# Forget-gate bias moved from broadcast tiles into the score matmul, with a shared causal mask tile and double-buffered key operands

A Trainium2 kernel in raw Bass, reviewed for correctness before it was run.

## The reference

~~~python
import math
import jax, jax.numpy as jnp
from jax import lax
import numpy as np
D_MODEL = 1024
BATCH = 1
SEQ = 512
DEPTH = 2
N_MIXERS = 2
N_HEADS = 16
HEAD_DIM = D_MODEL // N_HEADS
ATTN_WIDTH = N_HEADS * HEAD_DIM
Q_BLOCK = 128
CONV_WIDTH = D_MODEL
CONV_TAPS = 3
PLE_DIM = 256
N_ATTN_LAYERS = (DEPTH + 1) // 2
N_CONV_LAYERS = DEPTH // 2
ATTN_IN_COLS = 4 * ATTN_WIDTH + N_HEADS
CONV_IN_COLS = 4 * CONV_WIDTH
RMS_EPS = 1e-6
kernel_name = "fox_shortconv_interleaved_hybrid"
def rmsnorm(x, g):
    xf = x.astype(jnp.float32)
    y = xf * lax.rsqrt(jnp.mean(xf * xf, axis=-1, keepdims=True) + RMS_EPS)
    return (y * g.astype(jnp.float32)).astype(x.dtype)
def fox_attention(q, k, v, log_f):
    b, s, h, dh = q.shape
    nb = s // Q_BLOCK
    scale = 1.0 / math.sqrt(dh)
    c = jnp.cumsum(log_f, axis=1)
    c_keys = jnp.transpose(c, (0, 2, 1))
    q_blocks = jnp.transpose(q.reshape(b, nb, Q_BLOCK, h, dh), (1, 0, 2, 3, 4))
    c_blocks = jnp.transpose(c.reshape(b, nb, Q_BLOCK, h), (1, 0, 3, 2))
    starts = jnp.arange(nb, dtype=jnp.int32) * Q_BLOCK
    k_pos = jnp.arange(s, dtype=jnp.int32)
    def one_block(args):
        qi, ci, start = args
        logits = jnp.einsum('bqhd,bkhd->bhqk', qi, k).astype(jnp.float32) * scale
        logits = logits + ci[..., :, None] - c_keys[:, :, None, :]
        q_pos = start + jnp.arange(Q_BLOCK, dtype=jnp.int32)
        causal = k_pos[None, :] <= q_pos[:, None]
        logits = jnp.where(causal[None, None], logits, -jnp.inf)
        probs = jax.nn.softmax(logits, axis=-1)
        return jnp.einsum('bhqk,bkhd->bqhd', probs.astype(v.dtype), v)
    out = lax.map(one_block, (q_blocks, c_blocks, starts))
    return jnp.transpose(out, (1, 0, 2, 3, 4)).reshape(b, s, h, dh)
def fox_mixer(h, w_in, b_f, w_out):
    b, s, _ = h.shape
    proj = h @ w_in
    q = proj[..., 0 * ATTN_WIDTH:1 * ATTN_WIDTH].reshape(b, s, N_HEADS, HEAD_DIM)
    k = proj[..., 1 * ATTN_WIDTH:2 * ATTN_WIDTH].reshape(b, s, N_HEADS, HEAD_DIM)
    v = proj[..., 2 * ATTN_WIDTH:3 * ATTN_WIDTH].reshape(b, s, N_HEADS, HEAD_DIM)
    z = proj[..., 3 * ATTN_WIDTH:4 * ATTN_WIDTH]
    f_logit = proj[..., 4 * ATTN_WIDTH:].astype(jnp.float32) + b_f.astype(jnp.float32)
    log_f = jax.nn.log_sigmoid(f_logit)
    o = fox_attention(q, k, v, log_f).reshape(b, s, ATTN_WIDTH)
    return (o * jax.nn.silu(z)) @ w_out
def causal_depthwise_conv(u, w):
    s = u.shape[1]
    u_pad = jnp.pad(u, ((0, 0), (CONV_TAPS - 1, 0), (0, 0)))
    y = u_pad[:, 0:s] * w[0]
    for tap in range(1, CONV_TAPS):
        y = y + u_pad[:, tap:tap + s] * w[tap]
    return y
def conv_mixer(h, w_in, conv_w, w_out):
    proj = h @ w_in
    gate_b = proj[..., 0 * CONV_WIDTH:1 * CONV_WIDTH]
    gate_c = proj[..., 1 * CONV_WIDTH:2 * CONV_WIDTH]
    h_in = proj[..., 2 * CONV_WIDTH:3 * CONV_WIDTH]
    z = proj[..., 3 * CONV_WIDTH:4 * CONV_WIDTH]
    y = gate_b * causal_depthwise_conv(gate_c * h_in, conv_w)
    return (y * jax.nn.silu(z)) @ w_out
def setup_inputs(seed: int = 0) -> dict:
    key = jax.random.key(seed)
    ks = jax.random.split(key, 16)
    f32 = jnp.float32
    d = D_MODEL
    x = jax.random.normal(ks[0], (BATCH, SEQ, d), f32)
    p = jax.random.normal(ks[1], (DEPTH, BATCH, SEQ, PLE_DIM), f32)
    attn_w_in = jax.random.normal(ks[2], (N_ATTN_LAYERS, d, ATTN_IN_COLS), f32) * d ** -0.5
    attn_b_f = jax.random.uniform(ks[3], (N_ATTN_LAYERS, N_HEADS), f32, 1.0, 4.0)
    attn_w_out = jax.random.normal(ks[4], (N_ATTN_LAYERS, ATTN_WIDTH, d), f32) * ATTN_WIDTH ** -0.5
    conv_w_in = jax.random.normal(ks[5], (N_CONV_LAYERS, d, CONV_IN_COLS), f32) * d ** -0.5
    conv_kernel = jax.random.normal(ks[6], (N_CONV_LAYERS, CONV_TAPS, CONV_WIDTH), f32) * CONV_TAPS ** -0.5
    conv_w_out = jax.random.normal(ks[7], (N_CONV_LAYERS, CONV_WIDTH, d), f32) * CONV_WIDTH ** -0.5
    norm_pre = 1.0 + 0.05 * jax.random.normal(ks[8], (DEPTH, d), f32)
    norm_post = 1.0 + 0.05 * jax.random.normal(ks[9], (DEPTH, d), f32)
    pe_norm = 1.0 + 0.05 * jax.random.normal(ks[10], (DEPTH, d), f32)
    pe_w_gate = jax.random.normal(ks[11], (DEPTH, d, d), f32) * d ** -0.5
    pe_w_proj = jax.random.normal(ks[12], (DEPTH, PLE_DIM, d), f32) * PLE_DIM ** -0.5
    return {"x": x, "p": p,
            "attn_w_in": attn_w_in, "attn_b_f": attn_b_f, "attn_w_out": attn_w_out,
            "conv_w_in": conv_w_in, "conv_kernel": conv_kernel, "conv_w_out": conv_w_out,
            "norm_pre": norm_pre, "norm_post": norm_post,
            "pe_norm": pe_norm, "pe_w_gate": pe_w_gate, "pe_w_proj": pe_w_proj}
def reference(x, p, attn_w_in, attn_b_f, attn_w_out, conv_w_in, conv_kernel, conv_w_out,
              norm_pre, norm_post, pe_norm, pe_w_gate, pe_w_proj):
    for i in range(DEPTH):
        h = rmsnorm(x, norm_pre[i])
        j = i // N_MIXERS
        if i % N_MIXERS == 0:
            y = fox_mixer(h, attn_w_in[j], attn_b_f[j], attn_w_out[j])
        else:
            y = conv_mixer(h, conv_w_in[j], conv_kernel[j], conv_w_out[j])
        x = x + rmsnorm(y, norm_post[i])
        gate = jax.nn.sigmoid(rmsnorm(x, pe_norm[i]) @ pe_w_gate[i])
        x = x + gate * (p[i] @ pe_w_proj[i])
    return x
_drawn_inputs = setup_inputs
def setup_inputs(seed=0):
    import zlib
    import numpy as np
    out = dict(_drawn_inputs(seed))
    spreads = {}
    factors = {'pe_norm': 5.23}
    for name, (base, spread) in spreads.items():
        noise = np.random.default_rng([zlib.crc32(name.encode()), seed]).standard_normal(out[name].shape)
        drawn = base * np.exp(spread * noise) if base else spread * noise
        out[name] = __import__('jax').numpy.asarray(drawn.astype(out[name].dtype))
    for name, factor in factors.items():
        out[name] = (out[name] * factor).astype(out[name].dtype)
    return out
~~~

## The kernel before

This version passed the check below.

Parts that the change does not touch are left out, as marked.

~~~python
from contextlib import ExitStack
import numpy as np
import concourse.bass as bass
from concourse import mybir
F32 = mybir.dt.float32
F32R = mybir.dt.float32r
ALU = mybir.AluOpType
ACT = mybir.ActivationFunctionType
P = 128
SEQ = 512
D = 1024
KT = D // P
TT = SEQ // P
HEADS = 16
DH = D // HEADS
PAIRS = HEADS // 2
PLE = 256
PLE_KT = PLE // P
TAPS = 3
EPS = 1e-6
MASKED = -1e30
RING = 4
RAW = 2
LOGIT_BUFS = 4
PT_STEP = (TT - 1) * P
PLE_STEPS = KT // 2
WIDE = 2
STEP_QKVZ = 0
TAIL_STEPS = 2 * (KT - 1) + PLE_STEPS
STEP_OUT = [STEP_QKVZ + 4 * PAIRS, STEP_QKVZ + 4 * PAIRS + TAIL_STEPS + 4 * KT]
STEP_PLE = [s + KT - 1 for s in STEP_OUT]
STEP_GATE = [s + PLE_STEPS for s in STEP_PLE]
STEP_CONV = STEP_OUT[0] + TAIL_STEPS
SLOT_QKVZ = 0
SLOT_OUT = [SLOT_QKVZ + 4 * PAIRS, SLOT_QKVZ + 4 * PAIRS + 6 * KT]
SLOT_GATE = [s + KT for s in SLOT_OUT]
SLOT_CONV = SLOT_GATE[0] + KT
SLOTS = SLOT_GATE[1] + KT
PLE_AFTER = [6, 8]
F_PART = 32
TR_BANKS = 3
SUM_IN_PSUM = 3
USE_V = 0
USE_T = -8
ACT_H = [0, 3 * KT]
ACT_U = [KT, 4 * KT]
ACT_G = [2 * KT, 5 * KT]
SCORE_AT = {0: 0, 1: 1, 2: 2, 3: 3, 6: 4, 7: 5, 8: 6, 9: 7}
TRANSPOSE_AT = {3: 0, 4: 1, 5: 2, 6: 3, 9: 4, 10: 5, 11: 6, 12: 7}
PV_AT = {8: 0, 13: 1}
SUM_AT = {9: 0, 14: 1}
WEIGHTS_AT = 2
V_AT = 14
GROUPS = 16
PLE_COPY_AT = {1: [0], 2: [1], 3: [3]}
PLE_COPY_BEHIND = {2: [2]}
P_AT = 4
NORM_AFTER = KT - 3
SUMS = {1: [0], 3: [2, 1], 5: [4]}
MEANS = {3: 3, 5: 4}
TURN_0_WEIGHTS = {5: [0], 8: [1], 14: [2, 3]}
WARM = 11
LO_TILES = 2
def wait(eng, sem, count):
    if not isinstance(count, int) or count > 0:
        eng.wait_ge(sem, count)
def stream(slot):
    return slot + sum(slot > s + after for s in SLOT_OUT for after in PLE_AFTER)
def ple_stream(l, k):
    return stream(SLOT_OUT[l] + PLE_AFTER[k]) + 1
def tile_step(first, m):
    return first + m - (m > WIDE)
def trunk(nc, xT_in, pT_in, weights, f_in, b_f_in, pre_in, post_in, pe_in, taps_in, outT):
    negc_dram = nc.dram_tensor("negc_scratch", [HEADS, SEQ], F32).ap()
    ctx = ExitStack()
    with ctx:
        def sb(name, shape, dt=F32, at=ctx):
            return at.enter_context(nc.sbuf_tensor(name, shape, dt))
        def sem(name):
            return ctx.enter_context(nc.semaphore(name))
        xT = sb("xT", [P, KT, SEQ])
        act_hi = [sb(f"act{i}_hi", [P, KT, SEQ], F32R) for i in range(2)]
        act_lo = [sb(f"act{i}_lo", [P, KT, SEQ], F32R) for i in range(2)]
        w_raw = [sb(f"w_raw{i}", [P, KT, P]) for i in range(RAW)]
        w_hi = [sb(f"w_hi{i}", [P, KT, P], F32R) for i in range(RING)]
        w_lo = [sb(f"w_lo{i}", [P, KT, P], F32R) for i in range(RING)]
        ident = sb("ident", [P, P])
        future = sb("future", [P, P])
        mean_f = sb("mean_f", [P, P])
        g_pre = sb("g_pre", [P, 2, KT])
        g_post = sb("g_post", [P, 2, KT])
        g_pe = sb("g_pe", [P, 2, KT])
        taps = sb("taps", [P, TAPS, KT])
        rs = sb("rs", [P, SEQ])
        b_f = sb("b_f", [HEADS, 1])
        gap = sb("gap", [P, LOGIT_BUFS])
        nmax = sb("nmax", [P, LOGIT_BUFS])
# ... lines 98 to 102 left out
        ln_ms = sb("ln_ms", [P, SEQ], at=norms)
        f_part = ExitStack()
        f_raw = sb("f_raw", [P, KT, F_PART], at=f_part)
        f_w = sb("f_w", [P, KT, 2 * F_PART], F32R, f_part)
        f_min = sb("f_min", [HEADS, SEQ], at=f_part)
        f_half = sb("f_half", [HEADS, SEQ], at=f_part)
        f_x = [sb(f"f_x{i}", [HEADS, SEQ], at=f_part) for i in range(2)]
        f_abs = sb("f_abs", [HEADS, SEQ], at=f_part)
        f_ln = sb("f_ln", [HEADS, SEQ], at=f_part)
        f_negc = f_abs
        x_sq = [sb(f"x_sq{k}", [P, SEQ], at=f_part) for k in range(KT)]
        f_part.close()
        late = ExitStack()
        conv = ExitStack()
        cv_c = sb("cv_c", [P, SEQ], at=conv)
        cv_w = sb("cv_w", [P, TAPS - 1 + SEQ], at=conv)
        cv_y = [sb(f"cv_y{i}", [P, SEQ], at=conv) for i in range(2)]
        cv_z = sb("cv_z", [P, SEQ], at=conv)
        cv_t = sb("cv_t", [P, SEQ], at=conv)
# ... lines 122 to 139 left out
        o_half = sb("o_half", [P, SEQ], at=attn)
        o_u = sb("o_u", [P, SEQ], at=attn)
        v_st = sb("v_st", [P, TT, 4 * DH], F32R, attn)
        scaled = [sb(f"scaled{i}", [P, SEQ], at=attn) for i in range(2)]
        z_tanh = sb("z_tanh", [P, SEQ], at=attn)
        z_silu = sb("z_silu", [P, SEQ], at=attn)
        q_hi = [[sb(f"q_hi{b}{h}", [P, SEQ], F32R, attn) for h in range(2)] for b in range(2)]
        q_lo = [[sb(f"q_lo{b}{h}", [P, SEQ], F32R, attn) for h in range(2)] for b in range(2)]
        k_st = [[sb(f"k_st{b}{h}", [P, SEQ], F32R, attn) for h in range(2)] for b in range(2)]
        bias = [sb(f"bias{h}", [P, TT, SEQ], at=attn) for h in range(2)]
        attn.close()
        ps_pj = [ctx.enter_context(nc.psum_tensor(f"ps_pj{i}", [P, SEQ], F32)) for i in range(2)]
        ps_sc = [ctx.enter_context(nc.psum_tensor(f"ps_sc{i}", [P, SEQ], F32)) for i in range(2)]
        ps_tr = [ctx.enter_context(nc.psum_tensor(f"ps_tr{i}", [P, SEQ], F32)) for i in range(TR_BANKS)]
        ps_o = ctx.enter_context(nc.psum_tensor("ps_o", [P, SEQ], F32))
        ps_wide = ps_tr[2]
        ps_ple = [ps_sc[0], ps_sc[1], ps_tr[0], ps_tr[1]]
        x_loaded = [sem(f"x_loaded{k}") for k in range(KT)]
        f_loaded = sem("f_loaded")
# ... lines 159 to 173 left out
        tr_free = [sem(f"tr_free{i}") for i in range(TR_BANKS)]
        consts = sem("consts")
        x_sq_act = sem("x_sq_act")
        x_sum = sem("x_sum")
        act_hi_done = sem("act_hi_done")
        act_ready = sem("act_ready")
        f_chain = sem("f_chain")
        f_act = sem("f_act")
        negc_stored = sem("negc_stored")
        bias_loaded = [sem(f"bias_loaded{h}") for h in range(2)]
        bias_ready = [sem(f"bias_ready{h}") for h in range(2)]
        q_hi_done = sem("q_hi_done")
        q_lo_done = sem("q_lo_done")
        k_hi_done = sem("k_hi_done")
        qk_ready = sem("qk_ready")
        v_hi_done = sem("v_hi_done")
        z_tanh_done = sem("z_tanh_done")
        sc_done = sem("sc_done")
        logit_ready = sem("logit_ready")
        exp_done = sem("exp_done")
# ... lines 194 to 217 left out
        block = ctx.enter_context(nc.Block())
        def count(c, per, m0, jj):
            return c + per * m0 + 2 * per * jj
        def halved(c, per, m0, jj):
# ... lines 222 to 234 left out
        def causal(pt, i):
            part = pt[:, i * P:i * P + PT_STEP * (i + 1)]
            return part.rearrange("p (k c) -> p k c", c=PT_STEP)[:, :, 0:P]
        @block.sync
        def _(sp):
            def load_slot(slot, place):
                wait(sp, w_ready, slot - RAW + 1)
                src = weights[bass.ds(slot, 1), :, :].rearrange("o p (k c) -> p (o k) c", c=P)
                sp.dma_start(w_raw[place % RAW][:], src).then_inc(w_loaded[place % RAW], 16)
            def load_bias(a, h):
                wait(sp, logit_ready, 8 * a - 8 + 4 * h + 4)
                for i in range(TT):
                    n = (i + 1) * P
                    row = negc_dram[bass.ds(2 * a + h, 1), 0:n]
                    sp.dma_start(bias[h][:, i, 0:n], row.to_broadcast([P, n])).then_inc(bias_loaded[h], 16)
            for k in range(KT):
                sp.dma_start(xT[:, k, :], xT_in[k]).then_inc(x_loaded[k], 16)
                if k == 0:
                    sp.dma_start(g_pre[:], pre_in).then_inc(g_loaded[0], 16)
                    sp.dma_start(f_raw[:], f_in).then_inc(f_loaded, 16)
            sp.dma_start(b_f[:], b_f_in).then_inc(g_loaded[1], 16)
            for slot in range(4):
                load_slot(slot, slot)
            sp.wait_ge(f_chain, 1)
            sp.dma_start(negc_dram, f_negc[:]).then_inc(negc_stored, 16)
            sp.wait_ge(negc_stored, 16)
            load_slot(4, 4)
            load_bias(0, 0)
            load_slot(5, 5)
            load_slot(6, 6)
            load_bias(0, 1)
            sp.dma_start(g_post[:], post_in).then_inc(g_loaded[2], 16)
            sp.dma_start(g_pe[:], pe_in).then_inc(g_loaded[3], 16)
            sp.dma_start(taps[:], taps_in).then_inc(g_loaded[4], 16)
            for slot in range(7, 10):
                load_slot(slot, slot)
            def turn(m):
                load_bias(m, 0)
                load_slot(6 + 4 * m, 6)
                load_slot(7 + 4 * m, 7)
                load_bias(m, 1)
                load_slot(8 + 4 * m, 8)
                load_slot(9 + 4 * m, 9)
            with sp.Fori(1, PAIRS) as m:
                turn(m)
            after = stream(SLOT_CONV) + RAW
            for slot in range(6 + 4 * PAIRS, after):
                load_slot(slot, slot)
                if slot == 7 + 4 * PAIRS:
                    sp.wait_ge(act_ready, ACT_U[0] + KT)
                    sp.dma_start(p_in[:], pT_in[0]).then_inc(p_loaded, 16)
            with sp.Fori(0, KT) as m:
                for j in range(4):
                    load_slot(4 * m + after + j, after + j)
            sp.wait_ge(p_ready, 1)
            sp.dma_start(p_in[:], pT_in[1]).then_inc(p_loaded, 16)
            for slot in range(after + 4 * KT, stream(SLOTS)):
                load_slot(slot, slot)
            for m in range(KT):
                for i, tokens in enumerate(parts(1, m)):
                    sp.wait_ge(x_new, 3 * KT + m + i + 1)
                    sp.dma_start(outT[m, :, tokens], xT[:, m, tokens]).then_inc(stored, 16)
            sp.wait_ge(stored, 16 * (KT + 1))
        @block.gpsimd
        def _(pool):
            nc.gpsimd.memset(ident[:], 0.0).then_inc(consts, 1)
            pool.wait_ge(consts, 1)
            nc.gpsimd.affine_select(out=ident[:], in_=ident[:], compare_op=ALU.not_equal, fill=1.0, base=0,
                                    pattern=[[-1, P]], channel_multiplier=1).then_inc(consts, 1)
            nc.gpsimd.memset(mean_f[:], 1.0 / D).then_inc(consts, 1)
            nc.gpsimd.memset(future[:], 0.0).then_inc(consts, 1)
            pool.wait_ge(consts, 4)
            nc.gpsimd.affine_select(out=future[:], in_=future[:], compare_op=ALU.is_ge, fill=MASKED, base=0,
                                    pattern=[[-1, P]], channel_multiplier=1).then_inc(consts, 1)
            pool.wait_ge(consts, 5)
            def weight_lo(slot, place):
                pool.wait_ge(w_hi_done, slot + stream(place) - place + 1)
                if place in [slot + 4 for slot in SLOT_GATE]:
                    pool.wait_ge(w_ready, stream(place))
                for k in range(0, KT, LO_TILES):
                    tiles = slice(k, k + LO_TILES)
                    last = nc.gpsimd.tensor_tensor(w_lo[place % RING][:, tiles], w_raw[stream(place) % RAW][:, tiles],
                                                   w_hi[place % RING][:, tiles], ALU.subtract)
                last.then_inc(w_ready, 1)
            def mask(a, h):
                pool.wait_ge(bias_loaded[h], 64 * a + 64)
                for i in range(TT):
                    diagonal = bias[h][:, i, i * P:(i + 1) * P]
                    nc.gpsimd.tensor_tensor(diagonal, diagonal, future[:], ALU.add).then_inc(bias_ready[h], 1)
            def turn(m):
                weight_lo(3 + 4 * m, 3)
                weight_lo(4 + 4 * m, 4)
                mask(m, 0)
                weight_lo(5 + 4 * m, 5)
                weight_lo(6 + 4 * m, 6)
                mask(m, 1)
            pool.wait_ge(f_hi_done, 1)
            nc.gpsimd.tensor_tensor(f_w[:, :, F_PART:2 * F_PART], f_raw[:], f_w[:, :, 0:F_PART], ALU.subtract
                                    ).then_inc(f_ready, 1)
            pool.wait_ge(act_ready, KT)
            for slot in range(3):
                weight_lo(slot, slot)
            with pool.Fori(0, PAIRS) as m:
                turn(m)
            weight_lo(SLOT_OUT[0] + 3, SLOT_OUT[0] + 3)
            def add_square(n):
                if n % KT > 0:
                    pool.wait_ge(sq_ready, n - n // KT)
                    pool.wait_ge(acc_done, n)
                    nc.gpsimd.tensor_tensor(acc[:], acc[:], sq[n % 2][:], ALU.add).then_inc(acc_done, 1)
            for l in range(2):
                for m in range(KT):
# ... lines 347 to 356 left out
        def _(act):
# ... lines 358 to 381 left out
            def norm_scale(n, out, power=-0.5):
                act.wait_ge(ms_done, n + 1)
                nc.scalar.activation(ln_ms[:], ps_o[:], ACT.Ln, bias=EPS).then_inc(ln_done, 1)
                act.wait_ge(ln_done, n + 1)
                nc.scalar.activation(out, ln_ms[:], ACT.Exp, scale=power).then_inc(rs_ready, 1)
            def norm_keep():
                nc.scalar.activation(rs[:], ln_ms[:], ACT.Exp, scale=-0.5).then_inc(rs_kept, 1)
            act.wait_ge(f_done, 1)
            nc.scalar.copy(f_half[:], ps_sc[0][F_PART:F_PART + HEADS, :]).then_inc(f_half_done, 1)
            norm_scale(0, rs[:])
            weight_hi(1, 1)
            act.wait_ge(g_loaded[1], 16)
            act.wait_ge(f_scaled, 1)
            nc.scalar.activation(f_abs[:], f_x[1][:], ACT.Abs, bias=b_f[:]).then_inc(f_act, 1)
            act.wait_ge(f_act, 1)
            nc.scalar.activation(f_ln[:], f_abs[:], ACT.Exp, scale=-1.0).then_inc(f_act, 1)
            act.wait_ge(f_act, 2)
            nc.scalar.activation(f_ln[:], f_ln[:], ACT.Ln, bias=1.0).then_inc(f_act, 1)
            nc.scalar.preload_act_table(ACT.Tanh)
            weight_hi(2, 2)
            def score_exp(u, m0, jj):
                act.wait_ge(logit_ready, count(u + 1 - 8, 8, m0, jj))
                b, n = u % LOGIT_BUFS, (u % TT + 1) * P
                nc.scalar.activation(logit[b][:, 0:n], logit[b][:, 0:n], ACT.Exp, scale=-1.0, bias=nmax[:, b:b + 1],
                                     accum_out=rsum[:, b:b + 1]).then_inc(exp_done, 1)
            def pt_round(u, m0, jj):
                n = USE_T + 9 * m0 + u
                act.wait_ge(tr_done, count(USE_T + u + 1, 9, m0, jj))
                if u % TT == 0:
                    wait(act, pv_done, count(u // TT - 2, 2, m0, jj))
                i = u % TT
                nc.scalar.copy(causal(pt_hi, i), ps_tr[n % TR_BANKS][:, 0:(i + 1) * P].rearrange("p (k c) -> p k c", c=P)
                               ).then_inc(pt_hi_done, 1)
            def head_half(h, m0, jj):
                act.wait_ge(pv_done, count(h - 1, 2, m0, jj))
                wait(act, o_free, count(h + 1 - 4, 2, m0, jj))
                own, other = slice(h * DH, h * DH + DH), slice(DH - h * DH, 2 * DH - h * DH)
                nc.scalar.copy(o_half[own, :], ps_o[other, :]).then_inc(o_half_done, 1)
            def turn(m0, jj, project, attend):
                m = m0 + 2 * jj
                b = m0 % 2
                s = STEP_QKVZ + 4 * m0
                for g in range(GROUPS):
# ... lines 425 to 432 left out
                    if g in (4, 5) and project:
                        h = g - 4
                        act.wait_ge(pj_free[s % 2], halved(STEP_QKVZ, 4, m0, jj) + 1)
                        for r in range(2):
                            last = nc.scalar.copy(q_hi[b][h][r * DH:r * DH + DH, :], scaled[0][h * DH:h * DH + DH, :])
                        last.then_inc(q_hi_done, 1)
                    if g == 8 and project:
                        act.wait_ge(pj_free[(s + 1) % 2], halved(STEP_QKVZ + 1, 4, m0, jj) + 1)
                        for h in range(2):
                            own = slice(h * DH, h * DH + DH)
                            last = nc.scalar.copy(k_st[b][h][own, :], scaled[1][own, :])
                        last.then_inc(k_hi_done, 1)
                    if g == WEIGHTS_AT and not project:
                        weight_hi(SLOT_OUT[0] + 3, SLOT_OUT[0] + 3)
# ... lines 447 to 472 left out
            def square(n, src):
# ... lines 474 to 479 left out
                else:
                    wait(act, acc_done, n - 1)
                    nc.scalar.activation(sq[n % 2][:], src, ACT.Square).then_inc(sq_ready, 1)
            for l in range(2):
# ... lines 484 to 487 left out
                for m in range(KT):
# ... lines 489 to 499 left out
                    if m != WIDE:
                        last.then_inc(pj_free[s % 2], 1)
                    if m < KT - 1:
                        weight_hi(SLOT_OUT[l] + m + 4, SLOT_OUT[l] + m + 4)
# ... lines 504 to 524 left out
                def gate_copy(m):
                    wait(act, g_scaled, (WIDE + 1) * l)
                    s = STEP_GATE[l] + m
                    act.wait_ge(pj_done, s + 1)
# ... lines 529 to 568 left out
                            weight_hi(4 * m + slot, slot)
                        sz = STEP_CONV + 3
                        act.wait_ge(pj_free[sz % 2], sz // 2 + 1 + 2 * m)
                        nc.scalar.activation(cv_t[:], cv_z[:], ACT.Tanh, scale=0.5).then_inc(cz_tanh, 1)
                        act.wait_ge(cv_self, 6 * m + 6)
                        nc.scalar.copy(act_hi[0][:, bass.ds(m, 1), :], cv_z[:].rearrange("p (o c) -> p o c", o=1)
                                       ).then_inc(act_hi_done, 1)
        @block.vector
        def _(dve):
            added = 0
            for k in range(KT):
                dve.wait_ge(act_hi_done, k + 1)
                nc.vector.scalar_tensor_tensor(act_lo[0][:, k, :], xT[:, k, :], g_pre[:, 0, k:k + 1],
                                               act_hi[0][:, k, :], ALU.mult, ALU.subtract
                                               ).then_inc(act_ready, 1)
                for other in SUMS.get(k, []):
                    dve.wait_ge(x_sq_act, k + 1)
                    wait(dve, x_sum, added)
                    nc.vector.tensor_tensor(x_sq[k][:], x_sq[other][:], x_sq[k][:], ALU.add).then_inc(x_sum, 1)
                    added += 1
            dve.wait_ge(f_half_done, 1)
            nc.vector.tensor_tensor(f_x[0][:], ps_sc[0][0:HEADS, :], f_half[:], ALU.add).then_inc(f_sum, 1)
            dve.wait_ge(rs_ready, 1)
            dve.wait_ge(f_sum, 1)
            nc.vector.tensor_tensor(f_x[1][:], f_x[0][:], rs[0:HEADS, :], ALU.mult).then_inc(f_scaled, 1)
            dve.wait_ge(g_loaded[1], 16)
            dve.wait_ge(f_scaled, 1)
            nc.vector.tensor_scalar(f_min[:], f_x[1][:], b_f[:], 0.0, ALU.add, ALU.min).then_inc(f_floor, 1)
            dve.wait_ge(f_floor, 1)
            dve.wait_ge(f_act, 3)
            nc.vector.tensor_tensor_scan(f_negc[:], f_ln[:], f_min[:], 0.0, ALU.add, ALU.subtract).then_inc(f_chain, 1)
            def score_logits(u, m0, jj):
                h, i, b, n = u // TT, u % TT, u % LOGIT_BUFS, (u % TT + 1) * P
                dve.wait_ge(sc_done, count(u + 1 - 8, 8, m0, jj))
                if i == 0:
                    dve.wait_ge(bias_ready[h], count(0, 4, m0, jj))
                if u >= LOGIT_BUFS:
                    dve.wait_ge(tr_done, count(USE_T + u - 4 + 1, 9, m0, jj))
                else:
                    wait(dve, tr_done, count(USE_T - 9 + u + 4 + 1, 9, m0, jj))
                nc.vector.memset(gap[:, b:b + 1], 0.0)
                nc.vector.tensor_tensor_reduce(out=logit[b][:, 0:n], in0=ps_sc[u % 2][:, 0:n], in1=bias[h][:, i, 0:n],
                                               scale=-1.0, scalar=3e38, op0=ALU.add, op1=ALU.min,
                                               accum_out=nmax[:, b:b + 1]).then_inc(logit_ready, 1)
            def normalise(u, m0, jj):
                b, n = u % LOGIT_BUFS, (u % TT + 1) * P
                dve.wait_ge(exp_done, count(u + 1 - 8, 8, m0, jj))
                nc.vector.reciprocal(rrec[:, b:b + 1], rsum[:, b:b + 1]).then_inc(rec_done, 1)
                dve.wait_ge(rec_done, count(u + 1 - 8, 8, m0, jj))
                nc.vector.tensor_scalar(logit[b][:, 0:n], logit[b][:, 0:n], rrec[:, b:b + 1], None, ALU.mult
                                        ).then_inc(prob_ready, 1)
            def pt_rest(u, m0, jj):
                n, i = USE_T + 9 * m0 + u, u % TT
                dve.wait_ge(pt_hi_done, count(u + 1 - 8, 8, m0, jj))
                nc.vector.tensor_tensor(causal(pt_lo, i), ps_tr[n % TR_BANKS][:, 0:(i + 1) * P].rearrange("p (k c) -> p k c", c=P),
                                        causal(pt_hi, i), ALU.subtract).then_inc(tr_free[n % TR_BANKS], 1)
            def head_sum(h, m0, jj):
                dve.wait_ge(o_half_done, count(h - 1, 2, m0, jj))
                own = slice(h * DH, h * DH + DH)
                nc.vector.tensor_tensor(o_u[own, :], ps_o[own, :], o_half[own, :], ALU.add).then_inc(o_free, 1)
            def turn(m0, jj, project, attend):
                m = m0 + 2 * jj
                b = m0 % 2
                s = STEP_QKVZ + 4 * m0
                def scale(j):
                    bank = (s + j) % 2
                    dve.wait_ge(pj_done, count(STEP_QKVZ + j + 1, 4, m0, jj))
                    nc.vector.scalar_tensor_tensor(scaled[j % 2][:], ps_pj[bank][:], DH ** -0.5 if j == 0 else 1.0,
                                                   rs[:], ALU.mult, ALU.mult).then_inc(pj_free[bank], 1)
                for g in range(GROUPS):
# ... lines 639 to 650 left out
                        normalise(SCORE_AT[g - 1], m0, jj)
                    if attend and g in TRANSPOSE_AT:
                        pt_rest(TRANSPOSE_AT[g], m0, jj)
                    if g == 2 and attend:
                        dve.wait_ge(z_tanh_done, m)
                        nc.vector.scalar_tensor_tensor(z_silu[:], z_tanh[:], 1.0, scaled[1][:], ALU.add, ALU.mult)
                    if g in (5, 6) and project:
                        h = g - 5
                        dve.wait_ge(q_hi_done, count(h + 1, 2, m0, jj))
                        for r in range(2):
                            part = slice(h * DH, h * DH + DH)
                            last = nc.vector.tensor_tensor(q_lo[b][h][r * DH:r * DH + DH, :], scaled[0][part, :],
                                                           q_hi[b][h][part, :], ALU.subtract)
                        if h == 1:
                            last.then_inc(q_lo_done, 1)
                    if g in (9, 10) and project:
                        h = g - 9
                        dve.wait_ge(k_hi_done, m + 1)
                        own, other = slice(h * DH, h * DH + DH), slice(DH - h * DH, 2 * DH - h * DH)
                        last = nc.vector.tensor_tensor(k_st[b][h][other, :], scaled[1][own, :],
                                                       k_st[b][h][own, :], ALU.subtract)
                        if h == 1:
                            last.then_inc(qk_ready, 1)
                    if attend and g - 1 in SUM_AT:
                        head_sum(SUM_AT[g - 1], m0, jj)
                    if attend and g == GROUPS - 1:
                        dve.wait_ge(o_free, count(0, 2, m0, jj))
                        nc.vector.scalar_tensor_tensor(o_u[:], o_u[:], 0.5, z_silu[:], ALU.mult, ALU.mult
                                                       ).then_inc(u_ready, 1)
                    if g == GROUPS - 1 and project:
# ... lines 681 to 684 left out
                        for h in range(2):
                            last = nc.vector.tensor_tensor(dst[:, :, h, 1 - h, :], src[:, :, h, :],
                                                           dst[:, :, h, h, :], ALU.subtract)
                        last.then_inc(tr_free[n % TR_BANKS], 1)
                    if attend and g == GROUPS - 1:
                        dve.wait_ge(act_hi_done, m + KT)
                        tile = bass.ds(m - 1, 1)
                        nc.vector.tensor_tensor(act_lo[1][:, tile, :], o_u[:].rearrange("p (o c) -> p o c", o=1),
                                                act_hi[1][:, tile, :], ALU.subtract).then_inc(act_ready, 1)
            turn(0, 0, True, False)
            turn(1, 0, True, True)
# ... lines 696 to 700 left out
            def add_square(n):
                if n % KT > 0:
# ... lines 703 to 705 left out
                    out = acc if n % KT == KT - 1 else total
                    nc.vector.tensor_tensor(out[:], total[:], sq[n % 2][:], ALU.add).then_inc(acc_done, 1)
            def chain(ins):
                ins.then_inc(v_self, 1)
                chained[0] += 1
                return chained[0]
            for l in range(2):
                a_g, a_h = (act_hi[l], act_lo[l]), (act_hi[1 - l], act_lo[1 - l])
                def weight_lo(position, lo, hi):
                    dve.wait_ge(w_hi_done, position + 1)
                    dve.wait_ge(w_ready, position)
                    raw = w_raw[position % RAW][:].rearrange("p k c -> p (k c)")
                    nc.vector.tensor_tensor(lo, raw, hi, ALU.subtract).then_inc(w_ready, 1)
                def slot_lo(slot):
                    lo, hi = (w[slot % RING][:].rearrange("p k c -> p (k c)") for w in (w_lo, w_hi))
# ... lines 721 to 723 left out
                for m in range(KT):
# ... lines 725 to 730 left out
                    if m == P_AT:
                        dve.wait_ge(p_hi_done, l + 1)
                        nc.vector.tensor_tensor(p_lo[:], p_in[:], p_hi[:], ALU.subtract).then_inc(p_ready, 1)
                slot_lo(SLOT_GATE[l] + 3)
                dve.wait_ge(rs_ready, 3 * l + 2)
                links = {}
                for m in range(-1, KT + 1):
                    if 0 <= m < KT:
                        dve.wait_ge(v_self, links[m])
                        nc.vector.tensor_tensor(xT[:, m, :], xT[:, m, :], t_a[m % 2][:], ALU.add).then_inc(x_new, 1)
                    if m > 0:
                        dve.wait_ge(act_hi_done, ACT_G[l] + m)
# ... lines 743 to 772 left out
                for m in range(KT):
# ... lines 774 to 781 left out
                    for i, tokens in enumerate(parts(l, m)):
# ... lines 783 to 788 left out
                        nc.vector.scalar_tensor_tensor(xT[:, m, tokens], gated[:, tokens], 0.5, xT[:, m, tokens],
                                                       ALU.mult, ALU.add).then_inc(x_new, 1)
                gate_rest(KT - 2)
                gate_rest(KT - 1)
# ... lines 793 to 798 left out
                with dve.Fori(0, KT) as m:
# ... lines 800 to 811 left out
                    nc.vector.scalar_tensor_tensor(cv_y[1][:], cv_w[:, 1:1 + SEQ], taps[:, 1, bass.ds(m, 1)],
                                                   cv_y[0][:], ALU.mult, ALU.add).then_inc(cv_self, 1)
                    dve.wait_ge(cv_self, 6 * m + 2)
                    nc.vector.scalar_tensor_tensor(cv_y[0][:], cv_w[:, 0:SEQ], taps[:, 0, bass.ds(m, 1)],
                                                   cv_y[1][:], ALU.mult, ALU.add).then_inc(cv_self, 1)
                    dve.wait_ge(cv_self, 6 * m + 3)
                    dve.wait_ge(pj_done, 4 * m + s[2] + 1)
# ... lines 819 to 833 left out
                    nc.vector.tensor_tensor(act_lo[0][:, tile, :], cv_z[:].rearrange("p (o c) -> p o c", o=1),
                                            act_hi[0][:, tile, :], ALU.subtract).then_inc(act_ready, 1)
        @block.tensor
        def _(pe):
            def products(bank, place, a, ks, first, last, w=None, tokens=slice(0, SEQ)):
                for k in ks:
                    w_h = w_hi[place % RING][:, k, :] if w is None else w[k][0]
# ... lines 841 to 847 left out
            def transposes(n, tiles):
                for t, tile in enumerate(tiles):
                    last = nc.tensor.transpose(ps_tr[n % TR_BANKS][:, t * P:(t + 1) * P], tile, ident[:])
                last.then_inc(tr_done, 1)
            def norm_mean(n):
                pe.wait_ge(acc_done, KT * n)
                nc.tensor.matmul(ps_o[:], mean_f[:], acc[:], start=True, stop=True).then_inc(ms_done, 1)
            pe.wait_ge(consts, 3)
            for _ in range(WARM):
                nc.tensor.matmul(ps_tr[1][:, 0:P], mean_f[:], mean_f[:], start=True, stop=True)
# ... lines 858 to 883 left out
            def turn(m0, jj, project, attend):
                b = m0 % 2
                for g in range(GROUPS):
                    j = g // 4
                    s = STEP_QKVZ + 4 * m0 + j
                    if attend and g in TRANSPOSE_AT:
                        u = TRANSPOSE_AT[g]
                        pe.wait_ge(prob_ready, count(u + 1 - 8, 8, m0, jj))
                        wait(pe, tr_free[(USE_T + u) % TR_BANKS], tr_uses(USE_T + u, m0, jj))
                        transposes(USE_T + u, [logit[u % LOGIT_BUFS][:, k * P:(k + 1) * P] for k in range(u % TT + 1)])
                    if g == V_AT and project:
                        sv = STEP_QKVZ + 4 * m0 + 2
                        pe.wait_ge(pj_free[sv % 2], halved(STEP_QKVZ + 2, 4, m0, jj) + 1)
                        wait(pe, tr_free[USE_V % TR_BANKS], tr_uses(USE_V, m0, jj))
                        transposes(USE_V, [scaled[0][:, t * P:(t + 1) * P] for t in range(TT)])
                    if attend and g in SCORE_AT:
                        u = SCORE_AT[g]
                        h, i = u // TT, u % TT
                        if g == 0:
                            pe.wait_ge(qk_ready, count(0, 1, m0, jj))
                        if m0 == 1 and g == 0:
                            pe.wait_ge(f_sum, 1)
                        wait(pe, logit_ready, count(u - 8 - 1, 8, m0, jj))
                        queries, keys = slice(i * P, (i + 1) * P), slice(0, (i + 1) * P)
                        nc.tensor.matmul(ps_sc[u % 2][:, keys], q_hi[1 - b][h][:, queries], k_st[1 - b][h][:, keys],
                                         start=True, stop=False)
                        nc.tensor.matmul(ps_sc[u % 2][:, keys], q_lo[1 - b][h][:, queries], k_st[1 - b][h][:, keys],
                                         start=False, stop=True).then_inc(sc_done, 1)
                    if project and (m0 > 0 or j >= 2):
                        if g % 4 == 0:
                            pe.wait_ge(w_ready, count(SLOT_QKVZ + j + 1, 4, m0, jj))
                            wait(pe, pj_free[s % 2], halved(STEP_QKVZ + j, 4, m0, jj))
                        k = 2 * (g % 4)
                        end = products(ps_pj[s % 2], s, act0, [k, k + 1], 0, KT - 1)
                        if g % 4 == 3:
                            end.then_inc(pj_done, 1)
# ... lines 920 to 928 left out
                    if attend and g in PV_AT:
                        h = PV_AT[g]
                        n = USE_T + 4 * h + 3
                        pe.wait_ge(tr_free[n % TR_BANKS], tr_uses(n, m0, jj) + 1)
                        wait(pe, o_free, count(h - 2, 2, m0, jj))
                        for k in range(TT):
                            cols = slice(k * PT_STEP + k * P, k * PT_STEP + SEQ)
                            v = v_st[:, k, h * P:(h + 1) * P]
                            nc.tensor.matmul(ps_o[:, k * P:SEQ], v, pt_hi[:, cols], start=k == 0, stop=False)
                            last = nc.tensor.matmul(ps_o[:, k * P:SEQ], v, pt_lo[:, cols], start=False,
                                                    stop=k == TT - 1)
                        last.then_inc(pv_done, 1)
            turn(0, 0, True, False)
            turn(1, 0, True, True)
# ... lines 943 to 946 left out
            def weights_ready(slot, more=0):
                pe.wait_ge(w_ready, stream(slot) + 1 + more)
            def step(s, slot, a, tiles, tokens_in_turn=(slice(0, SEQ),), between={}):
                weights_ready(slot)
                for i, tokens in enumerate(tokens_in_turn):
# ... lines 952 to 1032 left out
def kernel(**inputs):
# ... lines 1034 to 1052 left out
    args = [nc.dram_tensor(name, v.shape, mybir.dt.from_np(v.dtype), kind="ExternalInput").ap()
            for name, v in arrays.items()]
    out = nc.dram_tensor("out_0", (KT, P, SEQ), F32, kind="ExternalOutput").ap()
# ... lines 1056 to 1059 left out
~~~

## The change

The per-key bias of the forget gate no longer travels as broadcast [128, n] tiles that GpSimd masks for every head. It is split into a rounded high part and a remainder, stored in DRAM, and loaded as two extra rows of a new key operand `k_neg`. Two rows of ones in `q_lo` meet those rows, so the second score matmul (66 rows) adds the bias while it computes the low-by-high product. One constant `mask` tile, sliced from the right, supplies the causal mask, which frees GpSimd and most of the bias DMA traffic.

~~~diff
--- before.py
+++ after.py
@@ -70,9 +70,9 @@
     return stream(SLOT_OUT[l] + PLE_AFTER[k]) + 1
 def tile_step(first, m):
     return first + m - (m > WIDE)
 def trunk(nc, xT_in, pT_in, weights, f_in, b_f_in, pre_in, post_in, pe_in, taps_in, outT):
-    negc_dram = nc.dram_tensor("negc_scratch", [HEADS, SEQ], F32).ap()
+    negc_dram = nc.dram_tensor("negc_scratch", [HEADS, 2, SEQ], F32).ap()
     ctx = ExitStack()
     with ctx:
         def sb(name, shape, dt=F32, at=ctx):
             return at.enter_context(nc.sbuf_tensor(name, shape, dt))
@@ -84,9 +84,9 @@
         w_raw = [sb(f"w_raw{i}", [P, KT, P]) for i in range(RAW)]
         w_hi = [sb(f"w_hi{i}", [P, KT, P], F32R) for i in range(RING)]
         w_lo = [sb(f"w_lo{i}", [P, KT, P], F32R) for i in range(RING)]
         ident = sb("ident", [P, P])
-        future = sb("future", [P, P])
+        mask = sb("mask", [P, SEQ])
         mean_f = sb("mean_f", [P, P])
         g_pre = sb("g_pre", [P, 2, KT])
         g_post = sb("g_post", [P, 2, KT])
         g_pe = sb("g_pe", [P, 2, KT])
@@ -108,9 +108,9 @@
         f_half = sb("f_half", [HEADS, SEQ], at=f_part)
         f_x = [sb(f"f_x{i}", [HEADS, SEQ], at=f_part) for i in range(2)]
         f_abs = sb("f_abs", [HEADS, SEQ], at=f_part)
         f_ln = sb("f_ln", [HEADS, SEQ], at=f_part)
-        f_negc = f_abs
+        f_negc = sb("f_negc", [HEADS, 2, SEQ], F32R, f_part)
         x_sq = [sb(f"x_sq{k}", [P, SEQ], at=f_part) for k in range(KT)]
         f_part.close()
         late = ExitStack()
         conv = ExitStack()
@@ -145,9 +145,9 @@
         z_silu = sb("z_silu", [P, SEQ], at=attn)
         q_hi = [[sb(f"q_hi{b}{h}", [P, SEQ], F32R, attn) for h in range(2)] for b in range(2)]
         q_lo = [[sb(f"q_lo{b}{h}", [P, SEQ], F32R, attn) for h in range(2)] for b in range(2)]
         k_st = [[sb(f"k_st{b}{h}", [P, SEQ], F32R, attn) for h in range(2)] for b in range(2)]
-        bias = [sb(f"bias{h}", [P, TT, SEQ], at=attn) for h in range(2)]
+        k_neg = [[sb(f"k_neg{b}{h}", [P, SEQ], F32R, attn) for h in range(2)] for b in range(2)]
         attn.close()
         ps_pj = [ctx.enter_context(nc.psum_tensor(f"ps_pj{i}", [P, SEQ], F32)) for i in range(2)]
         ps_sc = [ctx.enter_context(nc.psum_tensor(f"ps_sc{i}", [P, SEQ], F32)) for i in range(2)]
         ps_tr = [ctx.enter_context(nc.psum_tensor(f"ps_tr{i}", [P, SEQ], F32)) for i in range(TR_BANKS)]
@@ -179,10 +179,11 @@
         act_ready = sem("act_ready")
         f_chain = sem("f_chain")
         f_act = sem("f_act")
         negc_stored = sem("negc_stored")
-        bias_loaded = [sem(f"bias_loaded{h}") for h in range(2)]
-        bias_ready = [sem(f"bias_ready{h}") for h in range(2)]
+        negc_split = sem("negc_split")
+        negc_loaded = [sem(f"negc_loaded{h}") for h in range(2)]
+        ones_set = sem("ones_set")
         q_hi_done = sem("q_hi_done")
         q_lo_done = sem("q_lo_done")
         k_hi_done = sem("k_hi_done")
         qk_ready = sem("qk_ready")
@@ -240,44 +241,43 @@
             def load_slot(slot, place):
                 wait(sp, w_ready, slot - RAW + 1)
                 src = weights[bass.ds(slot, 1), :, :].rearrange("o p (k c) -> p (o k) c", c=P)
                 sp.dma_start(w_raw[place % RAW][:], src).then_inc(w_loaded[place % RAW], 16)
-            def load_bias(a, h):
-                wait(sp, logit_ready, 8 * a - 8 + 4 * h + 4)
-                for i in range(TT):
-                    n = (i + 1) * P
-                    row = negc_dram[bass.ds(2 * a + h, 1), 0:n]
-                    sp.dma_start(bias[h][:, i, 0:n], row.to_broadcast([P, n])).then_inc(bias_loaded[h], 16)
+            def load_negc(a0, jj, h):
+                wait(sp, sc_done, count(4 * h + 4 - 16, 8, a0, jj))
+                row = negc_dram[bass.ds(2 * (a0 + 2 * jj) + h, 1), :, :].rearrange("o t s -> (o t) s")
+                sp.dma_start(k_neg[a0 % 2][h][DH:DH + 2, :].bitcast(F32), row).then_inc(negc_loaded[h], 16)
             for k in range(KT):
                 sp.dma_start(xT[:, k, :], xT_in[k]).then_inc(x_loaded[k], 16)
                 if k == 0:
                     sp.dma_start(g_pre[:], pre_in).then_inc(g_loaded[0], 16)
                     sp.dma_start(f_raw[:], f_in).then_inc(f_loaded, 16)
             sp.dma_start(b_f[:], b_f_in).then_inc(g_loaded[1], 16)
             for slot in range(4):
                 load_slot(slot, slot)
-            sp.wait_ge(f_chain, 1)
-            sp.dma_start(negc_dram, f_negc[:]).then_inc(negc_stored, 16)
+            sp.wait_ge(negc_split, 2)
+            sp.dma_start(negc_dram, f_negc[:].bitcast(F32)).then_inc(negc_stored, 16)
             sp.wait_ge(negc_stored, 16)
             load_slot(4, 4)
-            load_bias(0, 0)
+            load_negc(0, 0, 0)
+            load_negc(0, 0, 1)
             load_slot(5, 5)
             load_slot(6, 6)
-            load_bias(0, 1)
             sp.dma_start(g_post[:], post_in).then_inc(g_loaded[2], 16)
             sp.dma_start(g_pe[:], pe_in).then_inc(g_loaded[3], 16)
             sp.dma_start(taps[:], taps_in).then_inc(g_loaded[4], 16)
             for slot in range(7, 10):
                 load_slot(slot, slot)
-            def turn(m):
-                load_bias(m, 0)
-                load_slot(6 + 4 * m, 6)
-                load_slot(7 + 4 * m, 7)
-                load_bias(m, 1)
-                load_slot(8 + 4 * m, 8)
-                load_slot(9 + 4 * m, 9)
-            with sp.Fori(1, PAIRS) as m:
-                turn(m)
+            def turn(m0, jj):
+                m = m0 + 2 * jj
+                load_negc(m0, jj, 0)
+                load_negc(m0, jj, 1)
+                for j in range(6, 10):
+                    load_slot(j + 4 * m, j)
+            turn(1, 0)
+            with sp.Fori(0, (PAIRS - 2) // 2) as jj:
+                turn(2, jj)
+                turn(3, jj)
             after = stream(SLOT_CONV) + RAW
             for slot in range(6 + 4 * PAIRS, after):
                 load_slot(slot, slot)
                 if slot == 7 + 4 * PAIRS:
@@ -301,13 +301,13 @@
             pool.wait_ge(consts, 1)
             nc.gpsimd.affine_select(out=ident[:], in_=ident[:], compare_op=ALU.not_equal, fill=1.0, base=0,
                                     pattern=[[-1, P]], channel_multiplier=1).then_inc(consts, 1)
             nc.gpsimd.memset(mean_f[:], 1.0 / D).then_inc(consts, 1)
-            nc.gpsimd.memset(future[:], 0.0).then_inc(consts, 1)
+            nc.gpsimd.memset(mask[:], 0.0).then_inc(consts, 1)
             pool.wait_ge(consts, 4)
-            nc.gpsimd.affine_select(out=future[:], in_=future[:], compare_op=ALU.is_ge, fill=MASKED, base=0,
+            own = mask[:, SEQ - P:SEQ]
+            nc.gpsimd.affine_select(out=own, in_=own, compare_op=ALU.is_ge, fill=MASKED, base=0,
                                     pattern=[[-1, P]], channel_multiplier=1).then_inc(consts, 1)
-            pool.wait_ge(consts, 5)
             def weight_lo(slot, place):
                 pool.wait_ge(w_hi_done, slot + stream(place) - place + 1)
                 if place in [slot + 4 for slot in SLOT_GATE]:
                     pool.wait_ge(w_ready, stream(place))
@@ -315,20 +315,11 @@
                     tiles = slice(k, k + LO_TILES)
                     last = nc.gpsimd.tensor_tensor(w_lo[place % RING][:, tiles], w_raw[stream(place) % RAW][:, tiles],
                                                    w_hi[place % RING][:, tiles], ALU.subtract)
                 last.then_inc(w_ready, 1)
-            def mask(a, h):
-                pool.wait_ge(bias_loaded[h], 64 * a + 64)
-                for i in range(TT):
-                    diagonal = bias[h][:, i, i * P:(i + 1) * P]
-                    nc.gpsimd.tensor_tensor(diagonal, diagonal, future[:], ALU.add).then_inc(bias_ready[h], 1)
             def turn(m):
-                weight_lo(3 + 4 * m, 3)
-                weight_lo(4 + 4 * m, 4)
-                mask(m, 0)
-                weight_lo(5 + 4 * m, 5)
-                weight_lo(6 + 4 * m, 6)
-                mask(m, 1)
+                for j in range(3, 7):
+                    weight_lo(j + 4 * m, j)
             pool.wait_ge(f_hi_done, 1)
             nc.gpsimd.tensor_tensor(f_w[:, :, F_PART:2 * F_PART], f_raw[:], f_w[:, :, 0:F_PART], ALU.subtract
                                     ).then_inc(f_ready, 1)
             pool.wait_ge(act_ready, KT)
@@ -574,8 +565,11 @@
                         nc.scalar.copy(act_hi[0][:, bass.ds(m, 1), :], cv_z[:].rearrange("p (o c) -> p o c", o=1)
                                        ).then_inc(act_hi_done, 1)
         @block.vector
         def _(dve):
+            for b in range(2):
+                for h in range(2):
+                    nc.vector.memset(q_lo[b][h][DH:DH + 2, :].bitcast(F32), 1.0).then_inc(ones_set, 1)
             added = 0
             for k in range(KT):
                 dve.wait_ge(act_hi_done, k + 1)
                 nc.vector.scalar_tensor_tensor(act_lo[0][:, k, :], xT[:, k, :], g_pre[:, 0, k:k + 1],
@@ -595,20 +589,24 @@
             dve.wait_ge(f_scaled, 1)
             nc.vector.tensor_scalar(f_min[:], f_x[1][:], b_f[:], 0.0, ALU.add, ALU.min).then_inc(f_floor, 1)
             dve.wait_ge(f_floor, 1)
             dve.wait_ge(f_act, 3)
-            nc.vector.tensor_tensor_scan(f_negc[:], f_ln[:], f_min[:], 0.0, ALU.add, ALU.subtract).then_inc(f_chain, 1)
+            nc.vector.tensor_tensor_scan(f_abs[:], f_ln[:], f_min[:], 0.0, ALU.add, ALU.subtract).then_inc(f_chain, 1)
+            dve.wait_ge(f_chain, 1)
+            nc.vector.tensor_copy(f_negc[:, 0, :], f_abs[:]).then_inc(negc_split, 1)
+            dve.wait_ge(negc_split, 1)
+            nc.vector.tensor_tensor(f_negc[:, 1, :], f_abs[:], f_negc[:, 0, :], ALU.subtract).then_inc(negc_split, 1)
             def score_logits(u, m0, jj):
                 h, i, b, n = u // TT, u % TT, u % LOGIT_BUFS, (u % TT + 1) * P
                 dve.wait_ge(sc_done, count(u + 1 - 8, 8, m0, jj))
-                if i == 0:
-                    dve.wait_ge(bias_ready[h], count(0, 4, m0, jj))
+                if m0 == 1 and u == 0:
+                    dve.wait_ge(consts, 5)
                 if u >= LOGIT_BUFS:
                     dve.wait_ge(tr_done, count(USE_T + u - 4 + 1, 9, m0, jj))
                 else:
                     wait(dve, tr_done, count(USE_T - 9 + u + 4 + 1, 9, m0, jj))
                 nc.vector.memset(gap[:, b:b + 1], 0.0)
-                nc.vector.tensor_tensor_reduce(out=logit[b][:, 0:n], in0=ps_sc[u % 2][:, 0:n], in1=bias[h][:, i, 0:n],
+                nc.vector.tensor_tensor_reduce(out=logit[b][:, 0:n], in0=ps_sc[u % 2][:, 0:n], in1=mask[:, SEQ - n:SEQ],
                                                scale=-1.0, scalar=3e38, op0=ALU.add, op1=ALU.min,
                                                accum_out=nmax[:, b:b + 1]).then_inc(logit_ready, 1)
             def normalise(u, m0, jj):
                 b, n = u % LOGIT_BUFS, (u % TT + 1) * P
@@ -656,18 +654,18 @@
                         nc.vector.scalar_tensor_tensor(z_silu[:], z_tanh[:], 1.0, scaled[1][:], ALU.add, ALU.mult)
                     if g in (5, 6) and project:
                         h = g - 5
                         dve.wait_ge(q_hi_done, count(h + 1, 2, m0, jj))
-                        for r in range(2):
-                            part = slice(h * DH, h * DH + DH)
-                            last = nc.vector.tensor_tensor(q_lo[b][h][r * DH:r * DH + DH, :], scaled[0][part, :],
-                                                           q_hi[b][h][part, :], ALU.subtract)
+                        part = slice(h * DH, h * DH + DH)
+                        last = nc.vector.tensor_tensor(q_lo[b][h][0:DH, :], scaled[0][part, :], q_hi[b][h][part, :],
+                                                       ALU.subtract)
                         if h == 1:
                             last.then_inc(q_lo_done, 1)
                     if g in (9, 10) and project:
                         h = g - 9
                         dve.wait_ge(k_hi_done, m + 1)
                         own, other = slice(h * DH, h * DH + DH), slice(DH - h * DH, 2 * DH - h * DH)
+                        nc.vector.tensor_copy(k_neg[b][h][0:DH, :], k_st[b][h][own, :])
                         last = nc.vector.tensor_tensor(k_st[b][h][other, :], scaled[1][own, :],
                                                        k_st[b][h][own, :], ALU.subtract)
                         if h == 1:
                             last.then_inc(qk_ready, 1)
@@ -902,13 +900,17 @@
                         if g == 0:
                             pe.wait_ge(qk_ready, count(0, 1, m0, jj))
                         if m0 == 1 and g == 0:
                             pe.wait_ge(f_sum, 1)
+                            pe.wait_ge(ones_set, 4)
+                        if i == 0:
+                            pe.wait_ge(negc_loaded[h], count(0, 16, m0, jj))
                         wait(pe, logit_ready, count(u - 8 - 1, 8, m0, jj))
                         queries, keys = slice(i * P, (i + 1) * P), slice(0, (i + 1) * P)
                         nc.tensor.matmul(ps_sc[u % 2][:, keys], q_hi[1 - b][h][:, queries], k_st[1 - b][h][:, keys],
                                          start=True, stop=False)
-                        nc.tensor.matmul(ps_sc[u % 2][:, keys], q_lo[1 - b][h][:, queries], k_st[1 - b][h][:, keys],
+                        nc.tensor.matmul(ps_sc[u % 2][:, keys], q_lo[1 - b][h][0:DH + 2, queries],
+                                         k_neg[1 - b][h][0:DH + 2, keys],
                                          start=False, stop=True).then_inc(sc_done, 1)
                     if project and (m0 > 0 or j >= 2):
                         if g % 4 == 0:
                             pe.wait_ge(w_ready, count(SLOT_QKVZ + j + 1, 4, m0, jj))
~~~

## The check

The check is the build for the chip, then a run in the instruction-level simulator with its race detector on. The run must end, and the outputs must be finite and agree with the reference within bounds. The ways it can end:

A. it passes
B. a data race: two accesses to the same memory (SBUF, PSUM or DRAM) that nothing orders, a PSUM bank conflict among them
C. a semaphore race: a wait that different increments can meet, or an increment or clear that is not ordered with a wait and can change what the wait sees
D. deadlock or hang: instructions wait on each other for ever, whether the build finds the cycle, the simulator stops, or the run times out
E. NaN or inf turns up in an output or on the way
F. wrong values: finite, but they differ from the reference by more than the check allows
G. a read of memory that was never written or still holds another tile's data, or an access out of bounds
H. the build refuses the kernel: no space, an operand or instruction that the hardware rules do not allow, or a check of the builder such as low-precision accumulation
I. the chip stops the program with an error

## The review, before the run

**Algebra and layout.** The first matmul gives q_hi·(k_hi + k_lo). The second gives q_lo·k_hi plus negc_hi + negc_lo. Only q_lo·k_lo is dropped, which is negligible. 1.0 and the rounded parts survive the F32 bitcasts. `mask[:, SEQ - n:SEQ]` puts the triangle on the last 128 keys, which is the diagonal block for every i.

**Initialisation.** `q_lo` rows 64–65 are set once, and the projection now writes only `[0:DH]`, so the ones persist. PE waits `ones_set` 4. `k_neg` rows 0–63 come from DVE under `qk_ready`, and rows 64–65 come from the DMA. DVE waits `consts` 5 before it reads `mask`.

**Aliasing.** `f_part` grows by 4 KiB to 35,840 bytes and shares space with the attention buffers. With `logit` and `pt_*` placed first, `q_lo` starts near 46–48 KiB, so the early memsets miss it. `scaled` overlaps some of the `x_sq` tiles. Their PE reads precede `ms_done`, then `rs_ready`, which DVE waits on first. `f_negc` overlaps only buffers written after scores, hence after `negc_stored`. `bias` (16 KiB) gives way to `k_neg` (8 KiB), so space is fine.

**Split chain.** `f_chain` 1, `negc_split` 1 and `negc_split` 2 order the scan, copy, subtract and store. SP waits `negc_stored` before any load.

**`k_neg` reuse.** Pair a overwrites pair a−2. The wait is `sc_done` ≥ 8a + 4h − 12, exactly the end of head h of pair a−2. DVE has passed every `sc_done` of the previous turn before it rewrites rows 0–63. Safe.

**Slots and deadlock.** SP turns 1 and 2..7 cover slots 10–37 as before. By the `sc_done` wait for pair m, slots to 4m+5 are issued, while turn m−1 needs only 4m−1. No cycle was found.

**`negc_loaded[h]`, the least trusted place.** The buffers are doubled by pair parity, but the semaphore is indexed by head alone. In turn a+1, PE waits `negc_loaded[h]` ≥ 16(a+1). SP issues the load for pair a+1 on the same semaphore after two conditions:
- `sc_done` ≥ 8a + 4h − 4, which concerns pair a−1;
- `load_slot(9 + 4a)`, which needs `w_ready` ≥ 4a+8, that is, slot 4a+7.

Slot 4a+7 appears to be rounded by ACT in turn a+1 at `WEIGHTS_AT = 2`. For project turns this is inferred from the visible non-project line. By then ACT has consumed score 0, so head 0's wait at g = 0 is behind it.

Head 1's wait falls at g = 6 (`SCORE_AT` maps 6 to u = 4), and nothing earlier observes head 1's load. SP can therefore issue pair a+1's increment while PE has not yet waited for pair a's.

With a = 0, PE waits for 16 on `negc_loaded[1]`, and both pair 0's and pair 1's DMA may already be adding to it. Either one, or a mixture, can meet the wait. The Trainium skill's DMA page ("DMA: Bandwidth & Descriptors") says completions on one issuing queue are not FIFO and asks for one semaphore per in-flight slot.

The earlier `load_bias` could not do this, because its `logit_ready` wait implied the previous group had been consumed. `w_loaded`, `x_loaded` and `g_loaded` likewise never leave a wait in the middle of unordered DMA increments. In simulated time pair 0's data probably lands long before, so values would be right, but a race detector judges ordering rather than luck. A `[b][h]` array of semaphores would close the gap.

**Smaller doubts.** The builder may object to F32R matmul operands written through F32 bitcasts, or to the 66-row contraction. Nothing shown forbids either.

Chances: A 24%, B 7%, C 54%, D 2%, E 1%, F 2%, G 1%, H 8%, I 1%.

Forecast: C

## The result

The version failed with a semaphore race.

~~~text
SemaphoreRace: SP (I-90) increments semaphore 143:negc_loaded1 from 16 to 32 and is not ordered after PE (I-2712)'s wait for it >= 16, which can be met by SP (I-75) (incremented it to 16) and also by this update: on hardware the wait may pass after either.
~~~

## The repair

A later version passed the same check. Against the failing version:

~~~diff
--- before.py
+++ after.py
@@ -175,19 +175,19 @@
         consts = sem("consts")
         x_sq_act = sem("x_sq_act")
         x_sum = sem("x_sum")
         act_hi_done = sem("act_hi_done")
         act_ready = sem("act_ready")
         f_chain = sem("f_chain")
         f_act = sem("f_act")
         negc_stored = sem("negc_stored")
         negc_split = sem("negc_split")
-        negc_loaded = [sem(f"negc_loaded{h}") for h in range(2)]
+        negc_loaded = [[sem(f"negc_loaded{b}{h}") for h in range(2)] for b in range(2)]
         ones_set = sem("ones_set")
         q_hi_done = sem("q_hi_done")
         q_lo_done = sem("q_lo_done")
         k_hi_done = sem("k_hi_done")
         qk_ready = sem("qk_ready")
         v_hi_done = sem("v_hi_done")
         z_tanh_done = sem("z_tanh_done")
         sc_done = sem("sc_done")
         logit_ready = sem("logit_ready")
@@ -239,19 +239,19 @@
         @block.sync
         def _(sp):
             def load_slot(slot, place):
                 wait(sp, w_ready, slot - RAW + 1)
                 src = weights[bass.ds(slot, 1), :, :].rearrange("o p (k c) -> p (o k) c", c=P)
                 sp.dma_start(w_raw[place % RAW][:], src).then_inc(w_loaded[place % RAW], 16)
             def load_negc(a0, jj, h):
                 wait(sp, sc_done, count(4 * h + 4 - 16, 8, a0, jj))
                 row = negc_dram[bass.ds(2 * (a0 + 2 * jj) + h, 1), :, :].rearrange("o t s -> (o t) s")
-                sp.dma_start(k_neg[a0 % 2][h][DH:DH + 2, :].bitcast(F32), row).then_inc(negc_loaded[h], 16)
+                sp.dma_start(k_neg[a0 % 2][h][DH:DH + 2, :].bitcast(F32), row).then_inc(negc_loaded[a0 % 2][h], 16)
             for k in range(KT):
                 sp.dma_start(xT[:, k, :], xT_in[k]).then_inc(x_loaded[k], 16)
                 if k == 0:
                     sp.dma_start(g_pre[:], pre_in).then_inc(g_loaded[0], 16)
                     sp.dma_start(f_raw[:], f_in).then_inc(f_loaded, 16)
             sp.dma_start(b_f[:], b_f_in).then_inc(g_loaded[1], 16)
             for slot in range(4):
                 load_slot(slot, slot)
             sp.wait_ge(negc_split, 2)
@@ -897,19 +897,19 @@
                     if attend and g in SCORE_AT:
                         u = SCORE_AT[g]
                         h, i = u // TT, u % TT
                         if g == 0:
                             pe.wait_ge(qk_ready, count(0, 1, m0, jj))
                         if m0 == 1 and g == 0:
                             pe.wait_ge(f_sum, 1)
                             pe.wait_ge(ones_set, 4)
                         if i == 0:
-                            pe.wait_ge(negc_loaded[h], count(0, 16, m0, jj))
+                            pe.wait_ge(negc_loaded[1 - b][h], 16 * ((m0 + 1) // 2) + 16 * jj)
                         wait(pe, logit_ready, count(u - 8 - 1, 8, m0, jj))
                         queries, keys = slice(i * P, (i + 1) * P), slice(0, (i + 1) * P)
                         nc.tensor.matmul(ps_sc[u % 2][:, keys], q_hi[1 - b][h][:, queries], k_st[1 - b][h][:, keys],
                                          start=True, stop=False)
                         nc.tensor.matmul(ps_sc[u % 2][:, keys], q_lo[1 - b][h][0:DH + 2, queries],
                                          k_neg[1 - b][h][0:DH + 2, keys],
                                          start=False, stop=True).then_inc(sc_done, 1)
                     if project and (m0 > 0 or j >= 2):
                         if g % 4 == 0:
~~~

## Why

**The fault.** The change doubles the key operand by pair parity but keeps one completion semaphore per head:

- `negc_loaded = [sem(f"negc_loaded{h}") for h in range(2)]`
- `sp.dma_start(k_neg[a0 % 2][h][DH:DH + 2, :].bitcast(F32), row).then_inc(negc_loaded[h], 16)`
- `pe.wait_ge(negc_loaded[h], count(0, 16, m0, jj))`

Loads of neighbouring pairs go to different buffers but add to the same counter. `load_negc` waits for `sc_done` ≥ 8a + 4h − 12. That protects the buffer, because it is the end of head h of pair a−2. It does not cover PE's wait for pair a−1, which uses the same semaphore.

**How the message arises.** For pair 1 and head 1 the count is 8 + 4 − 12 = 0. The helper `wait` emits nothing for an integer that is not positive, so `load_negc(1, 0, 1)` has no wait of its own.

The instruction numbers agree, if they run consecutively in SP's stream. Take I-75 as the first load on `negc_loaded[1]`, `load_negc(0, 0, 1)`:
- slots 5 and 6 take a wait and a DMA each, I-76 to I-79;
- `g_post`, `g_pe` and `taps` are I-80 to I-82;
- slots 7 to 9 are I-83 to I-88;
- the two waitless loads of `turn(1, 0)` are I-89 and I-90.

I-90 is therefore the load for pair 1, head 1, and it raises the semaphore from 16 to 32 as reported.

PE waits for 16 on this semaphore in its turn with m0 = 1, at g = 6, where `SCORE_AT` gives u = 4. The last wait SP passes before I-90 is that of `load_slot(9, 9)`, `w_ready` ≥ 8. Weight progress does not show that PE has reached g = 6. The wait for 16 can thus be met by I-75's increment or by I-90's, and the detector refuses it.

Head 0 has the same indexing, but the message names only head 1. Its wait stands earlier, at g = 0. Whether left-out ACT lines order it in every trip is not settled.

**The repair.** Three lines change: the declaration becomes `[b][h]`, the increment goes to `negc_loaded[a0 % 2][h]`, and PE waits for `16 * ((m0 + 1) // 2) + 16 * jj` on `negc_loaded[1 - b][h]`.

- m0 = 1 attends pair 0: parity 0, first load, 16.
- m0 = 2 attends pair 1 + 2jj: parity 1, 16 + 16jj.
- m0 = 3 attends pair 2 + 2jj: parity 0, 32 + 16jj.

The next increment on any of these semaphores now belongs to pair a+2. Its load waits for `sc_done` ≥ 8(a+2) + 4h − 12 = 8a + 4h + 4. That is the last score of head h of pair a, which follows PE's wait for that head in PE's own stream.

For the first two loads of each head the skipped wait is harmless, since they now fall on different semaphores. This is a cure: the existing buffer-reuse wait now orders the counter as well, and no prefetch is lost.

**Unrelated lines.** The `mask` tile, the ones in `q_lo`, the `f_negc` split, the 66-row matmul, the F32 bitcasts and the SBUF layout are untouched by the repair. They passed with it.

Another repair would keep one semaphore per head and make `load_negc` wait for pair a−1's scores. That would hold back the prefetch; not run.

## On a chip

Possibly, though no run on a chip is shown. The Trainium skill's page "DMA: Bandwidth & Descriptors" says that two DMAs in flight on one semaphore can satisfy a wait before the first has landed, and that an HWDGE transfer using few engines adds most of its 16 at once; a two-row load probably does so. The code puts four weight-slot loads with their waits between consecutive loads of one head, five between the first two, so the earlier data would probably have landed.

## The review in hindsight

The review named the fault, the semaphore, the head and the two competing loads, and chose C. The deciding step was to compare indices: "The buffers are doubled by pair parity, but the semaphore is indexed by head alone." It then asked what SP could have observed of PE's wait, and found that "Head 1's wait falls at g = 6" with nothing before it that reports back. Its `[b][h]` remedy is the one that passed.

One real flaw is small. It lists "`sc_done` ≥ 8a + 4h − 4" as a condition on the next load and then works the case a = 0. There the count for head 1 is 0, and `wait` emits no instruction at all. Evaluating the expression at that trip would have shown that the waits between the two loads are all `w_ready` waits of the weight slots.

Its argument that head 0 is covered rests, as it says, on lines that are left out. The message naming `negc_loaded1` agrees with it but does not prove it for every trip.

## What to carry to other kernels

When a buffer is doubled, consider doubling its completion semaphore by the same index, and with or without that check that each increment comes after the consumer's previous wait on that semaphore. A wait that protects the buffer's reuse two trips back does not by itself order a counter that is shared every trip. Put the first trips' numbers into each guard, because a helper that skips counts of zero or less may leave no wait there. The Trainium skill's DMA page gives the same rule: one semaphore per in-flight slot.
